# Two-layer hybrid linear-attention and differential-attention decoder with product-key expert feed-forward

A Trainium2 kernel in raw Bass, and a series of changes to it. Each change is traced through the code, then its result is given.

The sequence of 512 rows is cut into four 128-row tiles, and two layers give eight steps, followed by an `end` step. In a step TensorE, VectorE and ScalarE run the mixer stages of one tile and, where `TAILS` names tiles, the output projection, second norm and expert selection, passing PSUM banks by semaphore counts. The expert work of earlier tiles is threaded between these stages by `PLAN`: GpSimd gathers rows into the 16 slots of `ring`, VectorE's `dot` (`U`) multiplies a row with `n2U`, and ScalarE's `gelu` (`G`), VectorE's `gated_by` (`C`), TensorE's `rows_v` (`V`) and VectorE's `sums_in` (`S`) follow. `N` copies a tile's normed rows into `n2U`. Most VectorE instructions go through `link`, which waits for their own completion, and each of the eight steps ends in `meet`, where VectorE waits for its own drain, ScalarE and TensorE before it raises `step_go`.

## The inputs

The reference program's inputs, by name, type and shape:

~~~text
x: float32 [1, 512, 1024]
rel_bias: float32 [32, 4]
attn_norm: float32 [2, 1024]
w_in: float32 [2, 1024, 3592]
gdn_conv: float32 [2, 4, 1536]
gdn_a_log: float32 [2, 4]
gdn_dt_bias: float32 [2, 4]
gdn_out_norm: float32 [2, 128]
sc_conv: float32 [2, 3, 256]
diff_q_norm: float32 [2, 32]
diff_k_norm: float32 [2, 32]
diff_lambda: float32 [2, 4, 32]
diff_subln: float32 [2, 64]
w_out: float32 [2, 1024, 1024]
ffn_norm: float32 [2, 1024]
peer_wq: float32 [2, 1024, 2048]
peer_keys: float32 [2, 8, 2, 128, 128]
peer_u: float32 [2, 16384, 1024]
peer_v: float32 [2, 16384, 1024]
~~~

## The kernel

This version passes the check below. Parts that the changes do not touch are left out, as marked.

~~~python
import math
from contextlib import ExitStack
import concourse.bass as bass
import numpy as np
from concourse import mybir
P = 128
D = 1024
SEQ = 512
DEPTH = 2
TILES = SEQ // P
PAIRS = DEPTH * TILES
KC = D // P
EPS = 1e-6
GH = 4
TAPS = 4
SC_TAPS = 3
IN_W = 3592
C_Z, C_B, C_A, C_SC, C_DQ, C_DV = 1536, 2048, 2052, 2056, 2824, 3336
BLK = IN_W // 8
BUCKETS = 32
MASK_ROW = BUCKETS
ROWS_OH = 64
MASKED = -1e30
GW = 1024
STRIP = 512
STRIP_IN = 640
EXPERTS = 16384
TOPK = 16
PH = 8
K = PH * TOPK
UNIT = 4
HALF = K // 2
NV = HALF // UNIT
SLOTS = 16
LEVELS = 7
WSLOTS = 4
PG, PA, P_CW, P_SW, P_ON, P_QG, P_SUB, P_NA, P_DT, P_LAM = 0, 1024, 1032, 1080, 1086, 1214, 1278, 1342, 1346, 1350
P_W = 1351
MODE = ("solo", "follow") + ("lead", "follow") * 3
FRONT = {0: (0,), 2: (2, 3), 4: (4, 5), 6: (6, 7)}
BACK = {0: (1,)}
TAILS = {0: (0,), 1: (1,), 2: (), 3: (2, 3), 4: (), 5: (4, 5), 6: (), 7: (6, 7)}
def front_of(t):
    return FRONT.get(t, ())
def back_of(t):
    return BACK.get(t, ())
def order_of_banks(t):
    front, out = front_of(t), []
    out += [f"nT{i}.{k}" for k in front for i in range(2)]
    out += [f"pj{b}.{k}" for b in range(4) for k in front]
    out += [f"xT{i}.{t}" for i in range(3)]
    out += [f"pj{b}.{k}" for b in range(4, 8) for k in front]
    out += [f"{n}.{t}" for n in
            ["sT0", "sT1", "gcum", "grow"]
            + ["cN0", "cN1", "cN2", "qhT", "khT", "kbT", "kk", "qk", "qgT", "X0"]
            + [f"{n}{m}" for m in range(1, LEVELS - 1) for n in ("X", "D", "DT")] + ["dT", "X6", "DT6"]
            + ["wT", "vn", "oo", "sn", "lg00", "lg01", "yT", "lg10", "lg11"]
            + [n for h in range(2) for n in (f"aT{h}", f"lg{h+2}0", f"lg{h+2}1", f"pv{h}")] + ["aT2", "pv2", "aT3", "pv3", "zT"]]
    tails = TAILS[t]
    out += [f"op{i}.{k}" for i in range(2) for k in tails]
    out += [f"mT{i}.{k}" for k in tails for i in range(2)]
    out += [f"wq{i}.{k}" for i in range(4) for k in tails]
    out += [f"{n}{i}.{k}" for k in tails for n in ("qT", "sc") for i in range(4)]
    out += [f"nT{i}.{k}" for k in back_of(t) for i in range(2)]
    out += [f"pj{b}.{k}" for b in range(8) for k in back_of(t)]
    return out
def weights_of(t):
    out = []
    if front_of(t):
        out += [("pj", b, front_of(t)) for b in range(8)]
    if TAILS[t]:
        out += [("op", b, TAILS[t]) for b in range(2)] + [("wq", b, TAILS[t]) for b in range(4)]
    if back_of(t):
        out += [("pj", b, back_of(t)) for b in range(8)]
    return out
BANKS = 4
WEIGHTS = [(t, kind, b, who) for t in range(PAIRS) for kind, b, who in weights_of(t)]
FIRST_ITEM = {(kind, b, k): 2 * i for i, (t, kind, b, who) in enumerate(WEIGHTS) for k in who}
PRODUCT = {f"{kind}{b}.{who[-1]}": 2 * i + 2 for i, (t, kind, b, who) in enumerate(WEIGHTS)}
ALL_BANKS = [n for t in range(PAIRS) for n in order_of_banks(t)]
BANK = {n: (i % BANKS, i // BANKS + 1) for i, n in enumerate(ALL_BANKS)}
FULL = {}
_seen = [0] * BANKS
for _i, _n in enumerate(ALL_BANKS):
    _seen[_i % BANKS] += _n not in PRODUCT
    FULL[_n] = _seen[_i % BANKS]
TIMES = {"mx_ready": LEVELS, "eg_ready": 3, "gate_arg": 2, "g_ready": 2, "lg_ready": 8, "exp_ready": 8, "attn_ready": 4,
         "gates_arg": 2, "gates_exp": 2, "gelu_ready": 2, "gated": 2, "coef_ready": 2, "idx_ready": 2, "idxR_ready": 2}
def nth(name, k, i=1):
    return TIMES.get(name, 1) * k + i
SELECT = "sc:G r0:V r1:V r2:CV r3:V r5:V r9:V r11:V r13:V r15:V r17:V r20:V r21:V "
LEAD = ("n0:RR n1:U8 pj0:U7 pj1:U7 pj2:U7 pj3:U7 xT:U pj4:U5 pj5:U5 pj6:U5 pj7:U5 conv:U3 cN:U2 kbT:U2G X0:U2 L1:U3C L2:U3V L3:U3V L4:U3V L5:U3V L6:U3V "
        "vn:U6V sn:U3V y:UV at1:U6V2 at2:U6V2 at3:U6V2 pv3:U6V2 turn:U10G ")
FOLLOW = ("n0:NCRVVU4 pj0:U4V pj1:U4V pj2:U4V pj3:U4V xT:U2V pj4:U4V pj5:U4V pj6:U4V pj7:U4V conv:U3V cN:U3V kbT:U3V X0:U3V L1:U3V L2:U3 L3:U3S L4:U3R L5:U2G L6:U2 "
          "vn:U5C sn:U2V y:UV at1:U5V2 at2:U5V2 at3:U5V2 pv3:U4V op0:U8 op1:U8 nm:U wq0:U6 wq1:U6 wq2:U6 wq3:G sc:CNV "
          "r0:V r1:V r2:V r3:V r5:V r7:V r9:V r11:V r13:V r15:V r17:V r20:V r21:V s0:V s1:V s3:V s5:V s7:V s9:V s11:V s13:V s15:V turn:S ")
PLAN = {
    0: "turn:N",
    1: "n0:RU6 pj0:U4 pj1:U4 pj2:U4 pj3:U4 xT:U3 pj4:U3 pj5:U3 pj6:U3 pj7:U3 conv:U3 cN:U3 kbT:U3 X0:U3 "
       "L1:U4 L2:U4 L3:U4 L4:U4 L5:U3G L6:U2 wT:C vn:U2V sn:UV y:V at1:U5V at2:U5V at3:U5V pv3:U5V op0:U8R op1:U5V nm:U2 "
       "wq0:U5 wq1:U5 wq2:U5 wq3:U5 " + SELECT + "turn:N",
    2: "n0:R n1:U6 pj0:U3V pj1:U3V pj2:U3V pj3:U3V xT:U pj4:U3V pj5:U3V pj6:U3V pj7:U3V conv:U2V cN:UV kbT:U2V X0:UV L1:U3 L2:U3 L3:U2 L4:U2 L5:U2 L6:US "
       "vn:U4R sn:U2 y:U at1:U4 at2:U4G at3:U4C pv3:U4",
    3: "n0:U3 pj0:U pj1:UV pj2:U pj3:U xT: pj4:UV pj5:U pj6:U pj7:U conv:UV cN:U kbT:UV X0:U L1:U L2:UV L3:U L4:UV L5:U L6:U vn:U2V sn:U y:U at1:U2 at2:U2V at3:U2 pv3:U "
       "op0:U6 op1:U6 nm:U wq0:U4 wq1:U3 wq2:U3 wq3:G sc:CN r0:V r1:V r2:V r3:V r5:V r7:V r9:V r11:V r13:V r15:V r17:V r20:V r21:V "
       "s0:V s1:V s3:V s5:V s7:V s9:V s11:V s13:V s15:V s17:V s20:V turn:S",
    4: LEAD, 5: FOLLOW, 6: LEAD, 7: FOLLOW,
    8: "end:RR" + "U64" + "GU4C" + "U4V" * 15 + "NGVRU4C" + "U4V" * 15 + "GVSRU4C" + "U4V" * 15 + "GVC" + "V16S",
}
def each(kinds):
    out, number = [], ""
    for c in kinds + " ":
        if c.isdigit():
            number += c
            continue
        out += out[-1:] * (int(number or 1) - 1)
        number = ""
        out += [c] * (c != " ")
    return out
def schedule():
    out, row = {}, 0
    per_tile = {"U": K, "V": 2 * NV, "R": 2, "G": 2, "C": 2, "S": 1, "N": 1}
    n = dict.fromkeys(per_tile, 0)
    for t in range(PAIRS + 1):
        out[t] = []
        for part in PLAN[t].split():
            where, kinds = part.split(":")
            for kind in each(kinds):
                out[t].append((where, kind, n[kind] // per_tile[kind], n[kind] % per_tile[kind], row))
                n[kind] += 1
                row += {"U": 1, "V": UNIT}.get(kind, 0)
    assert all(n[k] == PAIRS * per_tile[k] for k in n), n
    return out
ORDER = schedule()
ROWS = [(kind, k, n) for t in ORDER for _, kind, k, n, _ in ORDER[t] for _ in range({"U": 1, "V": UNIT}.get(kind, 0))]
QUARTER = P // UNIT
WBUFS = 4
AHEAD = 2
def build(nc, x, rel_bias, attn_norm, w_in, gdn_conv, gdn_a_log, gdn_dt_bias, gdn_out_norm, sc_conv, diff_q_norm,
          diff_k_norm, diff_lambda, diff_subln, w_out, ffn_norm, peer_wq, peer_keys, peer_u, peer_v,
          bucket_onehot, out, strip_scr, keys_scr, par_scr, proj_scr):
    f32, i32, u32 = mybir.dt.float32, mybir.dt.int32, mybir.dt.uint32
    ALU = mybir.AluOpType
    ACT = mybir.ActivationFunctionType
    AX = mybir.AxisListType.X
    ctx = ExitStack()
    with ctx:
        def sb(name, cols, dt=f32):
            return ctx.enter_context(nc.sbuf_tensor(name, [P, cols], dt))
        def sem(name):
            return ctx.enter_context(nc.semaphore(name))
        hbuf = sb("hbuf", TILES * D)
        ring = sb("ring", SLOTS * D)
        par1, lam2, taps, sctaps, keys_in = ring[:, 0:P_W], ring[:, 2368:2624], ring[:, 2688:4224], ring[:, 4224:4480], ring[:, 4480:8576]
        bucket_of, bias_of, bias_wide, sketch, keys_out = ring[:, 8576:9600], ring[:, 9600:9604], ring[:, 9664:10176], ring[:, 10240:10896], ring[:, 12288:16384]
        wring = sb("wring", WSLOTS * 2048)
# ... lines 157 to 159 left out
        proj, projB = sb("proj", IN_W), sb("projB", IN_W)
        par = sb("par", P_W)
        state = sb("state", GH * P)
        strip = sb("strip", 4 * STRIP)
# ... lines 164 to 179 left out
        work = [ctx.enter_context(nc.psum_tensor(f"work{b}", [P, 512], f32)) for b in range(BANKS)]
        accs = ctx.enter_context(nc.psum_tensor("accs", [P, D], f32))
        n2U = ctx.enter_context(nc.psum_tensor("n2U", [P, D], f32))
        acc = [accs[:, 512 * c:512 * c + 512] for c in range(2)]
        idle = acc + [n2U[:, 512 * c:512 * c + 512] for c in range(2)]
        S = {n: sem(n) for n in (
# ... lines 186 to 193 left out
        row_in = [sem(f"row{r}") for r in range(SLOTS)]
        usedU, usedV, idx_ready, idxR_ready, blocks_ready = sem("usedU"), sem("usedV"), sem("idx_ready"), sem("idxR_ready"), sem("blocks_ready")
        wrow = [sem(f"weights{i}") for i in range(WSLOTS)]
        w_used = sem("w_used")
# ... lines 198 to 204 left out
        def v3(ap, b, c):
            return ap.rearrange("p (b c) -> p b c", b=b, c=c)
        def rep(ap, axis, n):
            s = list(ap.shape)
            return ap.unsqueeze(axis).to_broadcast(s[:axis] + [n] + s[axis:])
        def layer(j):
            return j // TILES
        def cut(ap, size, i):
            return ap[:, i * size:(i + 1) * size]
        conv_x, conv_y, sT, xs, tapv = ar[:, 0:1572], ar[:, 1572:3108], ar[:, 3108:3876], ar[:, 3876:4136], ar[:, 4136:5672]
        sq, kb, qhT, khT, kbT, qgT = ar[:, 0:1024], ar[:, 1024:1536], ar[:, 1536:2048], ar[:, 2048:2560], ar[:, 2560:3072], ar[:, 3072:3584]
        et, lt, xm, mxa = ar[:, 3584:4096], ar[:, 4096:4608], ar[:, 4608:5120], ar[:, 5120:5632]
        mxb, tm = ar[:, 0:512], ar[:, 512:1024]
        ttm = proj[:, 0:512]
        gbc, nwT, vnew, osb = proj[:, 0:512], kbT, xm, mxa
        qn, kn, vb = proj[:, 0:512], proj[:, 512:1024], proj[:, 1024:1536]
        nTk = ar[:, 3108:4132]
# ... lines 222 to 224 left out
        def best_of(k):
            return raw(k)[:, 2816:2944]
# ... lines 227 to 238 left out
        def wslot(i, n):
            s = (i % WSLOTS) * 2048
            return wring[:, s:s + 4 * n].rearrange("p (k n) -> p k n", k=4)
        def steps(step):
            for t in range(PAIRS):
                step(t)
            step(PAIRS)
        def raw(k):
            return (proj, projB)[k % 2]
        def n2(k):
            return (n2A, n2B)[k % 2]
        def mixed(k, kc):
            if k % 2 == 0:
                return nT[:, kc * P:(kc + 1) * P]
            return yscB[:, (kc - 4) * P:(kc - 3) * P] if kc in (4, 5) else ar[:, kc * P:(kc + 1) * P]
        def normed(k, kc):
            return (nT[:], mTB)[k % 2][:, kc * P:(kc + 1) * P]
        def par_of(l):
            return (par[:], par1)[l]
        def halves(ap, c):
            return ap[:, HALF * c:HALF * c + HALF].rearrange("p (j q) -> p q j", q=UNIT)
        def quarter(i):
            return slice(QUARTER * i, QUARTER * i + QUARTER)
        def columns(c, o):
            return slice(HALF * c + NV * o, HALF * c + NV * o + NV)
        def row_count(row):
            return 16 * (row // SLOTS + 1)
        def keys_wide(k):
            return P * (k % TILES + 1)
# ... lines 268 to 309 left out
        def _(pool):
            n = [0]
            def link(ins):
                n[0] += 1
                ins.then_inc(pro_pool, 1)
                pool.wait_ge(pro_pool, n[0])
# ... lines 316 to 343 left out
            def slot_free(row):
# ... lines 345 to 350 left out
                seen[kind] = done
                pool.wait_ge({"U": usedU, "V": usedV}[kind], done)
                pool.sem_inc(drained_tick, 1)
            def gather(table, idx, row):
                s = row % SLOTS
                nc.gpsimd.indirect_dma_start(ring[:, s * D:(s + 1) * D], None, table, bass.IndirectOffsetOnAxis(ap=idx, axis=0)).then_inc(row_in[s], 16)
# ... lines 357 to 373 left out
        def _(act):
# ... lines 375 to 386 left out
            def got(name, dst):
                empty(name, dst, 512)
# ... lines 389 to 394 left out
            def root(n):
                roots[0] += 1
                act.wait_ge(S["var_ready"], roots[0])
                nc.scalar.activation(sd[:, 0:n], var[:, 0:n], ACT.Sqrt).then_inc(S["sd_ready"], 1)
# ... lines 399 to 406 left out
            def blocks_to(k, q):
                for i in range(q if q % NV == 0 else q + AHEAD, min(q + AHEAD, q // NV * NV + NV - 1) + 1):
                    coef_blocks(k, i)
            def first_norm(k, src, junk_at):
                nc.scalar.activation(junk_at, src, ACT.Square, accum_out=ssq[:, 0:1]).then_inc(S["ssq1_ready"], 1)
                root(1)
# ... lines 413 to 506 left out
            def stage_t(t, mix):
                tails = TAILS[t]
                mix("op0")
                mix("op1")
                act.wait_ge(w_used, PRODUCT[f"op1.{tails[-1]}"])
                if t == 0:
                    act.wait_ge(pro_scr, 16 * 7)
                act.dma_start(keysT, keys_scr[layer(t):layer(t) + 1].rearrange("o p n -> p (o n)")).then_inc(S["keys_loaded"], 16)
                mix("nm")
                for k in tails:
                    act.wait_ge(S["h2_copied"], nth("h2_copied", k))
                    nc.scalar.activation(junk, n2(k)[:], ACT.Square, accum_out=ssq[:, 0:1]).then_inc(S["ssq2_ready"], 1)
                    root(1)
                for k in tails:
                    for i in range(2):
                        got(f"mT{i}.{k}", (mTB if k % 2 else nT[:])[:, 512 * i:512 * i + 512])
                for k in back_of(t):
                    act.wait_ge(pro_rest, 16)
                    first_norm(k, hbuf[:, k * D:(k + 1) * D], projB[:, 0:D])
                    act.wait_ge(S["normed1"], nth("normed1", k))
                for i in range(4):
                    mix(f"wq{i}")
                    for k in tails:
                        got(f"wq{i}.{k}", raw(k)[:, 512 * i:512 * i + 512])
                for k in tails:
                    for i in range(4):
                        got(f"qT{i}.{k}", qTp[:, 512 * i:512 * i + 512])
                    for i in range(4):
                        got(f"sc{i}.{k}", raw(k)[:, 512 * i:512 * i + 512])
                mix("sc")
                def second_out(blocks):
                    for f in back_of(t):
                        for b in blocks:
                            empty(f"pj{b}.{f}", raw(f)[:, b * BLK:(b + 1) * BLK], BLK)
                for f in back_of(t):
                    for i in range(2):
                        got_normed(f"nT{i}.{f}", nT[:, 512 * i:512 * i + 512], i)
                if t == TILES - 1:
                    act.wait_ge(S["normed2"], nth("normed2", t))
                    act.dma_start(par[:], par_scr[1:2].rearrange("o p n -> p (o n)")).then_inc(S["par_loaded"], 16)
                for k in tails:
                    r = "rs"[len(tails) > 1 and k == tails[-1]]
                    for c in range(2):
                        for i in range(8):
                            mix(f"{r}{11 * c + i}")
                        second_out(range(4 * c, 4 * c + 3))
                        act.wait_ge(S["gates_arg"], nth("gates_arg", k, c + 1))
                        b = best_of(k)[:, HALF * c:HALF * c + HALF]
                        nc.scalar.activation(b, b, ACT.Exp).then_inc(S["gates_exp"], 1)
                        for i in range(8, 11):
                            mix(f"{r}{11 * c + i}")
                        second_out(range(4 * c + 3, 4 * c + 4))
# ... lines 559 to 568 left out
            def coefs(k, c):
                act.wait_ge(S["gated"], nth("gated", k, c + 1))
                by_quarter(coefR[:], hid, c).then_inc(S["coef_ready"], 1)
            def gelu(k, c):
                act.wait_ge(usedU, K * k + HALF * (c + 1))
                h = hid[:, HALF * c:HALF * c + HALF]
                nc.scalar.activation(h, h, ACT.Gelu).then_inc(S["gelu_ready"], 1)
            def finish(t):
                if t == TILES - 1:
                    act.wait_ge(S["par_loaded"], 16)
                act.drain().then_inc(act_end, 1)
                act.wait_ge(step_go, t + 2)
                act.sem_inc(met, 1)
# ... lines 582 to 598 left out
            def prepare(name):
                if name == "pj2":
                    exps()
                if name == "conv":
                    strips_out()
                if name in ("at1", "at2"):
                    keys_back(4 * int(name[2]) - 4)
            act.drain().then_inc(act_end, 1)
            act.wait_ge(step_go, 1)
            act.sem_inc(met, 1)
            def step(t):
                def mix(name):
                    if t == 0:
                        prepare(name)
                    for where, kind, k, n, _ in ORDER[t]:
                        if where != name:
                            continue
                        if kind == "V":
                            blocks_to(k, n)
                        if kind == "G":
                            gelu(k, n)
                        if kind == "R":
                            row_numbers(k, n)
                        if kind == "C":
                            coefs(k, n)
                if t == PAIRS:
                    mix("end")
                    return
                front(t, mix)
                stage_a(t, mix)
                if TAILS[t]:
                    stage_t(t, mix)
                mix("turn")
                finish(t)
            steps(step)
        @block.tensor
        def _(pe):
            def fill(name):
                b, o = BANK[name]
                if o > 1:
                    pe.wait_ge(free[b], o - 1)
                return work[b]
            def filled(name, ins):
                ins.then_inc(full[BANK[name][0]], 1)
            def out_of(name):
                b, o = BANK[name]
                pe.wait_ge(free[b], o)
            def flip(name, blocks, cols=P):
                w = fill(name)
                for i, s in enumerate(blocks):
                    ins = nc.tensor.transpose(w[:, i * P:(i + 1) * P], s, ident[:])
                filled(name, ins)
            def blocks(ap, n):
                return [ap[:, i * P:(i + 1) * P] for i in range(n)]
            def heads(name, pairs):
                w = fill(name)
                for i, (l, r) in enumerate(pairs):
# ... lines 656 to 682 left out
            def first_left(k, kc):
                return (nTk if k % 2 else nT[:])[:, kc * P:(kc + 1) * P]
            def stage_a(t, mix):
                k, X, front = t, raw(t), front_of(t)
                mix("n0")
                mix("n1")
                for f in front:
                    pe.wait_ge(S["normed1"], nth("normed1", f))
# ... lines 691 to 695 left out
                for b in range(8):
# ... lines 697 to 699 left out
                    if b == 3:
# ... lines 701 to 703 left out
                        for i in range(3):
                            flip(f"xT{i}.{k}", blocks(X[:, 512 * i:512 * i + 512], 4))
                        mix("xT")
                for f in front:
                    for b in range(4, 8):
                        out_of(f"pj{b}.{f}")
                flip(f"sT0.{k}", blocks(X[:, C_SC:C_SC + 512], 4))
                flip(f"sT1.{k}", blocks(X[:, C_SC + 512:C_SC + 768], 2))
                mix("conv")
                pe.wait_ge(S["g_ready"], nth("g_ready", k))
                w = fill(f"gcum.{k}")
# ... lines 715 to 719 left out
                for i in range(3):
                    flip(f"cN{i}.{k}", blocks(conv_y[:, 512 * i:512 * i + 512], 4))
                mix("cN")
                pe.wait_ge(S["qk_scaled"], nth("qk_scaled", k))
                flip(f"qhT.{k}", blocks(qn, 4))
                flip(f"khT.{k}", blocks(kn, 4))
                pe.wait_ge(S["kb_ready"], nth("kb_ready", k))
                flip(f"kbT.{k}", blocks(kb, 4))
                mix("kbT")
                for n in ("qhT", "khT", "kbT"):
# ... lines 730 to 812 left out
            def stage_t(t, mix):
                tails = TAILS[t]
                for k in tails:
                    out_of(f"yT.{k}")
                    out_of(f"zT.{k}")
                    pe.wait_ge(S["ysc_ready"], nth("ysc_ready", k))
                for i in range(2):
                    product("op", i, tails, mixed, 512)
                    mix(f"op{i}")
                mix("nm")
                for k in tails:
                    pe.wait_ge(S["normed2"], nth("normed2", k))
                    for i in range(2):
                        flip(f"mT{i}.{k}", blocks(n2(k)[:, 512 * i:512 * i + 512], 4))
                for k in tails:
                    for i in range(2):
                        out_of(f"mT{i}.{k}")
                for i in range(4):
                    product("wq", i, tails, normed, 512)
                    mix(f"wq{i}")
                for k in tails:
                    for i in range(4):
                        out_of(f"wq{i}.{k}")
                        flip(f"qT{i}.{k}", blocks(raw(k)[:, 512 * i:512 * i + 512], 4))
                    pe.wait_ge(S["keys_loaded"], 16 * (1 + sum(bool(TAILS[s]) for s in range(t))))
                    for i in range(4):
                        out_of(f"qT{i}.{k}")
                        heads(f"sc{i}.{k}", [(qTp[:, 512 * i + a * P:512 * i + (a + 1) * P], keysT[:, 512 * i + a * P:512 * i + (a + 1) * P]) for a in range(4)])
                mix("sc")
                for f in back_of(t):
                    pe.wait_ge(S["normed1"], nth("normed1", f))
                    for i in range(2):
                        flip(f"nT{i}.{f}", blocks(second[:, 512 * i:512 * i + 512], 4))
                    for i in range(2):
                        out_of(f"nT{i}.{f}")
                    for b in range(8):
                        product("pj", b, (f,), lambda k, kc: nT[:, kc * P:(kc + 1) * P], BLK)
                for r in "rs"[:len(tails)]:
                    for i in range(22):
                        mix(f"{r}{i}")
# ... lines 853 to 892 left out
                def mix(name):
                    if t == 0:
                        prepare(name)
                    for where, kind, k, n, row in ORDER[t]:
                        if where == name and kind == "V":
                            rows_v(k, n, row)
# ... lines 899 to 909 left out
        def _(dve):
            count = {}
            V = nc.vector
            def link(ins, signal="dve_chain"):
                if isinstance(signal, str):
                    count[signal] = count.get(signal, 0) + 1
                    signal = (S[signal], count[signal])
                ins.then_inc(signal[0], 1)
                dve.wait_ge(*signal)
# ... lines 919 to 925 left out
            def emptied(name):
                b, o = BANK[name]
                dve.wait_ge(free[b], o)
# ... lines 929 to 934 left out
            def squares(tmp, ap, n, w):
                link(V.tensor_tensor(tmp, ap, ap, ALU.mult))
                link(V.tensor_reduce(ssq[:, 0:n], v3(tmp, n, w), AX, ALU.add))
            def dot(k, kk, row):
# ... lines 939 to 943 left out
                V.tensor_tensor_reduce(out=rw, in0=rw, in1=n2U[:], scale=1.0, scalar=0.0, op0=ALU.mult, op1=ALU.add,
                                       accum_out=hid[:, kk:kk + 1]).then_inc(usedU, 1)
            def top16(n, w, src, vals, inds, mix, r, o0):
                for part in range(2):
# ... lines 948 to 967 left out
            def stage_a(t, mix):
# ... lines 969 to 971 left out
                if front:
                    link(V.tensor_copy(proj[:, 0:1024], cut(hbuf, D, jj)), "h1_copied")
                mix("n0")
                x3, y3, t3 = v3(conv_x, 12, 131), v3(conv_y, 12, P), v3(tapv, 12, P)
                link(V.tensor_copy(x3[:, :, 0:3], v3(hist[:], 12, 3)))
                for f in front:
# ... lines 978 to 980 left out
                    first_norm(f, at, at)
                mix("n1")
                for b in range(4):
                    mix(f"pj{b}")
                for i in range(3):
                    emptied(f"xT{i}.{k}")
                cw = v3(par[:, P_CW:P_CW + 48], 12, TAPS)
                def tap(t):
                    link(V.tensor_tensor(t3, x3[:, :, t:t + P], rep(cw[:, :, t], 2, P), ALU.mult))
                    link(V.tensor_tensor(y3, y3, t3, ALU.add), "conv_done" if t == TAPS - 1 else "dve_chain")
                link(V.tensor_tensor(y3, x3[:, :, 0:P], rep(cw[:, :, 0], 2, P), ALU.mult))
                tap(1)
                mix("xT")
                mix("pj4")
                if front:
                    emptied(f"pj4.{k}")
                link(V.tensor_tensor(xa, X[:, C_A:C_A + 4], par[:, P_DT:P_DT + 4], ALU.add))
                link(V.tensor_scalar(ga1, xa, -1.0, None, ALU.mult))
                link(V.tensor_tensor(ga1, ga1, xa, ALU.min), "gate_arg")
                tap(2)
                mix("pj5")
                dve.wait_ge(S["gate_exp"], nth("gate_exp", k))
                link(V.tensor_scalar(ga1, ga1, 1.0, None, ALU.add), "gate_arg")
                tap(3)
                mix("pj6")
                dve.wait_ge(S["gate_ln"], nth("gate_ln", k))
                link(V.scalar_tensor_tensor(out=g, in0=xa, scalar=0.0, in1=ga2, op0=ALU.max, op1=ALU.add))
                link(V.tensor_tensor(g, g, par[:, P_NA:P_NA + 4], ALU.mult), "g_ready")
                link(V.tensor_copy(v3(gbc, 4, P), rep(g, 2, P)), "g_ready")
                link(V.memset(hist[:], 0.0) if last else V.tensor_copy(v3(hist[:], 12, 3), x3[:, :, P:P + 3]))
                mix("pj7")
                emptied(f"sT0.{k}")
                emptied(f"sT1.{k}")
                s3, sw = v3(xs, 2, P + 2), v3(par[:, P_SW:P_SW + 6], 2, SC_TAPS)
                ya, yb = v3(tapv[:, 0:256], 2, P), v3(tapv[:, 256:512], 2, P)
                link(V.tensor_copy(s3[:, :, 0:2], v3(shist[:], 2, 2)))
                link(V.tensor_tensor(s3[:, :, 2:P + 2], v3(sT[:, 256:512], 2, P), v3(sT[:, 512:768], 2, P), ALU.mult))
                link(V.tensor_tensor(ya, s3[:, :, 0:P], rep(sw[:, :, 0], 2, P), ALU.mult))
                for i in range(1, SC_TAPS):
                    link(V.tensor_tensor(yb, s3[:, :, i:i + P], rep(sw[:, :, i], 2, P), ALU.mult))
                    link(V.tensor_tensor(ya, ya, yb, ALU.add))
                link(V.tensor_tensor(yscB[:] if k % 2 else nT[:, 512:768], tapv[:, 0:256], sT[:, 0:256], ALU.mult), "ysc_ready")
                link(V.memset(shist[:], 0.0) if last else V.tensor_copy(v3(shist[:], 2, 2), s3[:, :, P:P + 2]))
                mix("conv")
                emptied(f"gcum.{k}")
                link(V.tensor_tensor(gdif, gl, gc, ALU.subtract), "gc_ready")
                w, fr = filled(f"grow.{k}")
                link(V.tensor_tensor(v3(et, 4, P), v3(w[:], 4, P), rep(gc, 2, P), ALU.subtract), fr)
                link(V.tensor_scalar(et, et, 0.0, None, ALU.min), "et_arg")
                mix("cN")
                emptied(f"cN0.{k}")
                emptied(f"cN1.{k}")
                qk = proj[:, 0:1024]
                squares(sq, qk, 8, P)
                root(8, 1.0)
                link(V.tensor_scalar(rstd[:, 0:4], rstd[:, 0:4], P ** -0.5, None, ALU.mult))
                link(V.tensor_tensor(v3(qk, 8, P), v3(qk, 8, P), rep(rstd[:, 0:8], 2, P), ALU.mult), "qk_scaled")
                dve.wait_ge(S["gb_sig"], nth("gb_sig", k))
                link(V.tensor_tensor(v3(kb, 4, P), v3(kn, 4, P), rep(beta, 2, P), ALU.mult), "kb_ready")
                emptied(f"cN2.{k}")
                link(V.tensor_tensor(v3(vb, 4, P), v3(vb, 4, P), rep(beta, 2, P), ALU.mult))
                mix("kbT")
                dve.wait_ge(S["eg_ready"], nth("eg_ready", k, 3))
                filled(f"qhT.{k}")
                link(V.tensor_tensor(v3(qn, 4, P), v3(qn, 4, P), rep(eg, 2, P), ALU.mult), "qg_ready")
                filled(f"kbT.{k}")
                link(V.tensor_tensor(v3(kb, 4, P), v3(kb, 4, P), rep(eg, 2, P), ALU.mult))
                link(V.tensor_tensor(v3(kn, 4, P), v3(kn, 4, P), rep(ed, 2, P), ALU.mult), "kd_ready")
                dve.wait_ge(S["et_ready"], nth("et_ready", k))
                w, fr = filled(f"kk.{k}")
                link(V.tensor_tensor(lt, w[:], et, ALU.mult), fr)
                w, fr = filled(f"qk.{k}")
                link(V.tensor_tensor(et, w[:], et, ALU.mult), fr)
                link(V.tensor_tensor(v3(et, 4, P), v3(et, 4, P), rep(triu[:], 1, 4), ALU.mult), "at_ready")
                def level(m):
                    link(V.scalar_tensor_tensor(out=v3((mxa, mxb)[m % 2], 4, P), in0=rep(depth[:], 1, 4), scalar=m + 1.0, in1=v3(lt, 4, P),
                                                op0=ALU.is_equal, op1=ALU.mult), "mx_ready")
                level(0)
                level(1)
                mix("X0")
                w, fr = filled(f"X0.{k}")
                link(V.tensor_tensor(v3(tm, 4, P), rep(ident[:], 1, 4), v3(w[:], 4, P), ALU.subtract), fr)
                filled(f"qgT.{k}")
                link(V.tensor_tensor(v3(ttm, 4, P), rep(ident[:], 1, 4), v3(mxa, 4, P), ALU.subtract), "TT_ready")
                dqk = X[:, C_DQ:C_DQ + 512]
                for m in range(1, LEVELS):
# ... lines 1067 to 1071 left out
                    if m == 3:
                        root(16, 32)
                        link(V.tensor_tensor(v3(dqk, 16, 32), v3(dqk, 16, 32), rep(rstd[:, 0:16], 2, 32), ALU.mult))
                        d4 = dqk.rearrange("p (a b c) -> p a b c", a=2, b=8)
                        link(V.tensor_tensor(d4, d4, rep(v3(par[:, P_QG:P_QG + 64], 2, 32), 2, 8), ALU.mult), "dqk_ready")
                    if m < LEVELS - 1:
                        w, fr = filled(f"D{m}.{k}")
                        link(V.tensor_tensor(tm, tm, w[:], ALU.subtract), fr)
                    w, fr = filled(f"DT{m}.{k}")
                    link(V.tensor_tensor(ttm, ttm, w[:], ALU.subtract), fr)
                mix("wT")
                mix("vn")
                w, fr = filled(f"sn.{k}")
                link(V.tensor_tensor(v3(state[:], 4, P), v3(state[:], 4, P), rep(egl, 2, P), ALU.mult))
                link(V.tensor_tensor(state[:], state[:], w[:], ALU.add), fr)
                if last:
                    link(V.memset(state[:], 0.0))
                mix("sn")
                emptied(f"oo.{k}")
                squares(dsq, osb, 4, P)
                root(4, P)
                link(V.tensor_tensor(v3(osb, 4, P), v3(osb, 4, P), rep(rstd[:, 0:4], 2, P), ALU.mult))
                link(V.tensor_tensor(v3(osb, 4, P), v3(osb, 4, P), rep(par[:, P_ON:P_ON + P], 1, 4), ALU.mult))
                dve.wait_ge(S["z_silu"], nth("z_silu", k))
                link(V.tensor_tensor(osb, osb, X[:, C_Z:C_Z + 512], ALU.mult), "y_ready")
# ... lines 1097 to 1131 left out
            def stage_t(t, mix):
                tails = TAILS[t]
                for i in range(2):
                    mix(f"op{i}")
                    for k in tails:
                        w, fr = filled(f"op{i}.{k}")
                        hh = hbuf[:, k % TILES * D + 512 * i:k % TILES * D + 512 * i + 512]
                        link(V.tensor_tensor(hh, hh, w[:], ALU.add), fr)
                for k in tails:
                    link(V.tensor_copy(n2(k)[:], cut(hbuf, D, k % TILES)), "h2_copied")
                mix("nm")
                if t == 0:
                    dve.wait_ge(pro_ffn, 32)
                    dve.wait_ge(pro_rest, 16)
                for k in tails:
                    dve.wait_ge(S["ssq2_ready"], nth("ssq2_ready", k))
                    root(1, D)
                    link(V.scalar_tensor_tensor(out=n2(k)[:], in0=n2(k)[:], scalar=rstd[:, 0:1], in1=par[:, PG:PG + D],
                                                op0=ALU.mult, op1=ALU.mult), "normed2")
                for f in back_of(t):
                    first_norm(f, hbuf[:, f * D:(f + 1) * D], second)
                for i in range(4):
                    mix(f"wq{i}")
                mix("sc")
                for k in tails:
                    for c in range(2):
                        select(t, k, c, mix)
            def select(t, k, c, mix):
                r = "rs"[len(TAILS[t]) > 1 and k == TAILS[t][-1]]
                topv, topi, topf = raw(k)[:, 2048:2304], raw(k)[:, 2304:2560].bitcast(u32), raw(k)[:, 2560:2816]
                pos, posx = raw(k)[:, 2944:3072].bitcast(u32), raw(k)[:, 3072:3200].bitcast(u32)
                posf, e0, e1 = raw(k)[:, 3200:3328], raw(k)[:, 3328:3456], raw(k)[:, 3456:3584]
                def part(ap, n):
                    return ap[:, n * c:n * c + n]
                o, hc = 11 * c, slice(PH // 2 * c, PH // 2 * c + PH // 2)
                for i in range(2):
                    emptied(f"sc{2 * c + i}.{k}")
                tv, tf, cd, oh = part(topv, 128), part(topf, 128), part(cand, 1024), part(onehot, 1024)
                bs, ps, px, pf, ea, eb = (part(x, HALF) for x in (best_of(k), pos, posx, posf, e0, e1))
# ... lines 1171 to 1174 left out
                if c == 0:
                    for i in range(4):
                        emptied(f"sc{i}.{TAILS[t][-1]}")
                link(V.tensor_tensor(cd.rearrange("p (h a b) -> p h a b", h=PH // 2, a=TOPK), rep(t4[:, :, 0, :], 3, TOPK), rep(t4[:, :, 1, :], 2, TOPK), ALU.add))
                top16(PH // 2, 256, cd, bs, ps, mix, r, o + 4)
                b3 = v3(bs, PH // 2, TOPK)
                gs, gr = part(gsum, PH // 2), part(grec, PH // 2)
                link(V.tensor_copy(gs, b3[:, :, 0]))
                link(V.tensor_tensor(b3, b3, rep(gs, 2, TOPK), ALU.subtract), "gates_arg")
                o4 = oh.rearrange("p (h k a) -> p h k a", h=PH // 2, k=TOPK)
                for half, e in ((0, ea), (1, eb)):
# ... lines 1186 to 1189 left out
                    link(V.tensor_copy(pf, px))
                    link(V.tensor_tensor(v3(oh, HALF, TOPK), rep(pf, 2, TOPK), rep(iota16[:], 1, HALF), ALU.is_equal))
                    link(V.tensor_tensor(o4, o4, rep(i4[:, :, half, :], 2, TOPK), ALU.mult))
                    link(V.tensor_reduce(e, v3(oh, HALF, TOPK), AX, ALU.add))
                    mix(f"{r}{o + 8 + half}")
# ... lines 1195 to 1200 left out
                link(V.reciprocal(gr, gs))
                link(V.tensor_tensor(v3(part(gateU[k % 2][:], HALF), PH // 2, TOPK), b3, rep(gr, 2, TOPK), ALU.mult))
                mix(f"{r}{o + 10}")
            def sums_in(k):
# ... lines 1205 to 1207 left out
            def gated_by(k, c):
                dve.wait_ge(S["gelu_ready"], nth("gelu_ready", k, c + 1))
                h = slice(HALF * c, HALF * c + HALF)
                link(V.tensor_tensor(hid[:, h], hid[:, h], gateU[k % 2][:, h], ALU.mult), "gated")
            def meet(t):
                dve.drain().then_inc(dve_drained, 1)
                dve.wait_ge(dve_drained, t + 2)
                dve.wait_ge(act_end, t + 2)
                dve.wait_ge(pe_end, t + 2)
                dve.sem_inc(met, 1)
                dve.sem_inc(step_go, 1)
            def step(t):
                def mix(name):
                    if t == 0 and name == "n1":
                        prepare()
                    for where, kind, k, n, row in ORDER[t]:
                        if where != name:
                            continue
                        if kind == "U":
                            dot(k, n, row)
                        if kind == "S":
                            sums_in(k)
                        if kind == "C":
                            gated_by(k, n)
                        if kind == "N":
                            if k:
                                dve.wait_ge(usedU, K * k)
                            link(V.tensor_copy(n2U[:], n2(k)[:]))
                        if kind == "S" and t == PAIRS:
                            dve.sem_inc(out_ready, 1)
                if t == PAIRS:
                    mix("end")
                    return
                stage_a(t, mix)
                if TAILS[t]:
                    stage_t(t, mix)
                mix("turn")
                meet(t)
            n = [0]
            def plink(ins):
                n[0] += 1
                ins.then_inc(pro_chain, 1)
                dve.wait_ge(pro_chain, n[0])
            def prepare():
                plink(V.memset(bias_wide[0:ROWS_OH], 0.0))
                plink(V.memset(bias_wide[MASK_ROW:MASK_ROW + 1], MASKED))
                strict, col, row, xr, sh = sketch[:, 0:128], sketch[:, 128:256].bitcast(i32), sketch[:, 256:384].bitcast(i32), sketch[:, 384:512].bitcast(i32), sketch[:, 512:640]
                for i in range(UNIT):
                    V.tensor_copy(stack[quarter(i), :], ident[quarter(i), quarter(i)])
                plink(V.tensor_copy(iota16[:], sketch[:, 640:656].bitcast(i32)))
                plink(V.tensor_tensor(xr, col, row, ALU.bitwise_xor))
# ... lines 1259 to 1271 left out
                for l in range(DEPTH):
                    pl = par_of(l)
                    plink(V.tensor_copy(v3(pl[:, P_CW:P_CW + 48], 12, TAPS), v3(accs[:, 0:96], 12, 8)[:, :, TAPS * l:TAPS * l + TAPS]))
                    plink(V.tensor_copy(v3(pl[:, P_SW:P_SW + 6], 2, SC_TAPS), v3(accs[:, 128:144], 2, 8)[:, :, SC_TAPS * l:SC_TAPS * l + SC_TAPS]))
                    plink(V.tensor_scalar(pl[:, P_QG:P_QG + 32], pl[:, P_QG:P_QG + 32], 32 ** -0.5, None, ALU.mult))
                    init = 0.8 - 0.6 * math.exp(-0.3 * l)
                    plink(V.tensor_scalar(pl[:, P_SUB:P_SUB + 64], pl[:, P_SUB:P_SUB + 64], 1.0 - init, None, ALU.mult))
                dve.wait_ge(pro_bias, 32)
                V.tensor_copy(v3(bias_wide[0:BUCKETS], 4, P), rep(bias_of[0:BUCKETS], 2, P)).then_inc(pro_dve, 1)
                dve.wait_ge(pro_exp, 3)
                for l in range(DEPTH):
# ... lines 1283 to 1294 left out
_INS = ["x", "rel_bias", "attn_norm", "w_in", "gdn_conv", "gdn_a_log", "gdn_dt_bias", "gdn_out_norm", "sc_conv", "diff_q_norm",
# ... lines 1296 to 1307 left out
def kernel(**inputs):
# ... lines 1309 to 1314 left out
    for name in _INS + ["bucket_onehot"]:
        a = _np.ascontiguousarray(inputs[name] if name in inputs else _bucket_onehot())
        arrays[f"in_{name}"] = a
        args.append(nc.dram_tensor(f"in_{name}", a.shape, _mybir.dt.from_np(a.dtype), kind="ExternalInput").ap())
    args.append(nc.dram_tensor("out_0", (1, SEQ, D), _mybir.dt.float32, kind="ExternalOutput").ap())
    args.append(nc.dram_tensor("strip_scr", (4, P, GW), _mybir.dt.float32).ap())
    args.append(nc.dram_tensor("keys_scr", (DEPTH, P, 2048), _mybir.dt.float32).ap())
    args.append(nc.dram_tensor("par_scr", (DEPTH, P, P_W), _mybir.dt.float32).ap())
    args.append(nc.dram_tensor("proj_scr", (P, IN_W), _mybir.dt.float32).ap())
# ... lines 1324 to 1327 left out
~~~

## The check

Each version is built for the chip and then run in the instruction-level simulator with its race detector on. The run must end, and the outputs must be finite and agree with the reference within bounds. A version can fail by a data race (a PSUM bank conflict among them), a semaphore race, a deadlock, NaN or inf, wrong values, a read of memory that it has not written, or a refusal by the build. The simulator fills memory that was never written with NaN and refuses most reads of bytes that still belong to an earlier tile.

## Change 1, to the kernel above

~~~diff
--- before.py
+++ after.py
@@ -35,11 +35,11 @@
 LEVELS = 7
 WSLOTS = 4
 PG, PA, P_CW, P_SW, P_ON, P_QG, P_SUB, P_NA, P_DT, P_LAM = 0, 1024, 1032, 1080, 1086, 1214, 1278, 1342, 1346, 1350
-P_W = 1351
+P_W = 1352
 MODE = ("solo", "follow") + ("lead", "follow") * 3
 FRONT = {0: (0,), 2: (2, 3), 4: (4, 5), 6: (6, 7)}
 BACK = {0: (1,)}
-TAILS = {0: (0,), 1: (1,), 2: (), 3: (2, 3), 4: (), 5: (4, 5), 6: (), 7: (6, 7)}
+TAILS = {t: (t,) for t in range(PAIRS)}
 def front_of(t):
     return FRONT.get(t, ())
 def back_of(t):
@@ -88,35 +88,21 @@
          "gates_arg": 2, "gates_exp": 2, "gelu_ready": 2, "gated": 2, "coef_ready": 2, "idx_ready": 2, "idxR_ready": 2}
 def nth(name, k, i=1):
     return TIMES.get(name, 1) * k + i
-SELECT = "sc:G r0:V r1:V r2:CV r3:V r5:V r9:V r11:V r13:V r15:V r17:V r20:V r21:V "
-LEAD = ("n0:RR n1:U8 pj0:U7 pj1:U7 pj2:U7 pj3:U7 xT:U pj4:U5 pj5:U5 pj6:U5 pj7:U5 conv:U3 cN:U2 kbT:U2G X0:U2 L1:U3C L2:U3V L3:U3V L4:U3V L5:U3V L6:U3V "
-        "vn:U6V sn:U3V y:UV at1:U6V2 at2:U6V2 at3:U6V2 pv3:U6V2 turn:U10G ")
-FOLLOW = ("n0:NCRVVU4 pj0:U4V pj1:U4V pj2:U4V pj3:U4V xT:U2V pj4:U4V pj5:U4V pj6:U4V pj7:U4V conv:U3V cN:U3V kbT:U3V X0:U3V L1:U3V L2:U3 L3:U3S L4:U3R L5:U2G L6:U2 "
-          "vn:U5C sn:U2V y:UV at1:U5V2 at2:U5V2 at3:U5V2 pv3:U4V op0:U8 op1:U8 nm:U wq0:U6 wq1:U6 wq2:U6 wq3:G sc:CNV "
-          "r0:V r1:V r2:V r3:V r5:V r7:V r9:V r11:V r13:V r15:V r17:V r20:V r21:V s0:V s1:V s3:V s5:V s7:V s9:V s11:V s13:V s15:V turn:S ")
+SELECT = "sc:G r0:V r1:V r2:CV r3:V r5:V r9:V r11:V r13:V r15:V r17:V r20:V r21:V turn:N "
+LEAD = ("n0:R n1:UUUUUUUU pj0:UUUUUUU pj1:UUUUUUUV pj2:UUUUUUU pj3:UUUUUUUV xT:U pj4:UUUU pj5:UUUUV pj6:UUUUV pj7:UUUUUUUUU conv:V "
+        "cN:UV kbT:UV X0:V L1:UUUV L2:UV L3:UV L4:UGV L5:U L6:UUS wT:C vn:UUUUUV sn:V y:V at1:UUUUUV at2:UUUUUV at3:UUUUU pv3:UUUUU op0:UUUUUUUUR op1:UUUUUV nm:U "
+        "wq0:UUUUUU wq1:UUUUUV wq2:UUUUU wq3:UUUUV " + SELECT)
+FOLLOW = ("n0:RUUUUUUV pj0:UUUU pj1:UUUU pj2:UUUU pj3:UUUU xT:UUV pj4:UU pj5:UUV pj6:UU pj7:UUV conv:UUV cN:UUV kbT:UUV "
+          "X0:UUV L1:UUUV L2:UU L3:UUV L4:UU L5:UUV L6:UUU vn:UUUUUUU sn:UUUV y:GSC at1:UUUUVV at2:UUUUUVV at3:UUUUUVV pv3:UUUUU op0:UUUUUUUUURV op1:UUUUUU nm:UU "
+          "wq0:UUUUUUU wq1:UUUUUUU wq2:UUUUUUU wq3:UUUUUUUV " + SELECT)
 PLAN = {
     0: "turn:N",
-    1: "n0:RU6 pj0:U4 pj1:U4 pj2:U4 pj3:U4 xT:U3 pj4:U3 pj5:U3 pj6:U3 pj7:U3 conv:U3 cN:U3 kbT:U3 X0:U3 "
-       "L1:U4 L2:U4 L3:U4 L4:U4 L5:U3G L6:U2 wT:C vn:U2V sn:UV y:V at1:U5V at2:U5V at3:U5V pv3:U5V op0:U8R op1:U5V nm:U2 "
-       "wq0:U5 wq1:U5 wq2:U5 wq3:U5 " + SELECT + "turn:N",
-    2: "n0:R n1:U6 pj0:U3V pj1:U3V pj2:U3V pj3:U3V xT:U pj4:U3V pj5:U3V pj6:U3V pj7:U3V conv:U2V cN:UV kbT:U2V X0:UV L1:U3 L2:U3 L3:U2 L4:U2 L5:U2 L6:US "
-       "vn:U4R sn:U2 y:U at1:U4 at2:U4G at3:U4C pv3:U4",
-    3: "n0:U3 pj0:U pj1:UV pj2:U pj3:U xT: pj4:UV pj5:U pj6:U pj7:U conv:UV cN:U kbT:UV X0:U L1:U L2:UV L3:U L4:UV L5:U L6:U vn:U2V sn:U y:U at1:U2 at2:U2V at3:U2 pv3:U "
-       "op0:U6 op1:U6 nm:U wq0:U4 wq1:U3 wq2:U3 wq3:G sc:CN r0:V r1:V r2:V r3:V r5:V r7:V r9:V r11:V r13:V r15:V r17:V r20:V r21:V "
-       "s0:V s1:V s3:V s5:V s7:V s9:V s11:V s13:V s15:V s17:V s20:V turn:S",
-    4: LEAD, 5: FOLLOW, 6: LEAD, 7: FOLLOW,
-    8: "end:RR" + "U64" + "GU4C" + "U4V" * 15 + "NGVRU4C" + "U4V" * 15 + "GVSRU4C" + "U4V" * 15 + "GVC" + "V16S",
+    1: "n0:RUUUUUU pj0:UUUU pj1:UUUU pj2:UUUU pj3:UUUU xT:UUU pj4:UUU pj5:UUU pj6:UUU pj7:UUU conv:UUU cN:UUU kbT:UUU X0:UUU "
+       "L1:UUUU L2:UUUU L3:UUUU L4:UUUU L5:UUUG L6:UU wT:C vn:UUV sn:UV y:V at1:UUUUUV at2:UUUUUV at3:UUUUUV pv3:UUUUUV op0:UUUUUUUUR op1:UUUUUV nm:UU "
+       "wq0:UUUUU wq1:UUUUU wq2:UUUUU wq3:UUUUU " + SELECT,
+    2: LEAD, 3: FOLLOW, 4: LEAD, 5: FOLLOW, 6: LEAD, 7: FOLLOW,
+    8: "end:R" + "UUUUUV" * 12 + "UUUUGUUUUSRUUUUC" + "UUUUV" * 14 + "GVVC" + "V" * 16 + "S",
 }
-def each(kinds):
-    out, number = [], ""
-    for c in kinds + " ":
-        if c.isdigit():
-            number += c
-            continue
-        out += out[-1:] * (int(number or 1) - 1)
-        number = ""
-        out += [c] * (c != " ")
-    return out
 def schedule():
     out, row = {}, 0
     per_tile = {"U": K, "V": 2 * NV, "R": 2, "G": 2, "C": 2, "S": 1, "N": 1}
@@ -125,7 +111,7 @@
         out[t] = []
         for part in PLAN[t].split():
             where, kinds = part.split(":")
-            for kind in each(kinds):
+            for kind in kinds:
                 out[t].append((where, kind, n[kind] // per_tile[kind], n[kind] % per_tile[kind], row))
                 n[kind] += 1
                 row += {"U": 1, "V": UNIT}.get(kind, 0)
@@ -628,7 +614,6 @@
                 stage_a(t, mix)
                 if TAILS[t]:
                     stage_t(t, mix)
-                mix("turn")
                 finish(t)
             steps(step)
         @block.tensor
@@ -1016,8 +1001,8 @@
                 link(V.tensor_copy(s3[:, :, 0:2], v3(shist[:], 2, 2)))
                 link(V.tensor_tensor(s3[:, :, 2:P + 2], v3(sT[:, 256:512], 2, P), v3(sT[:, 512:768], 2, P), ALU.mult))
                 link(V.tensor_tensor(ya, s3[:, :, 0:P], rep(sw[:, :, 0], 2, P), ALU.mult))
-                for i in range(1, SC_TAPS):
-                    link(V.tensor_tensor(yb, s3[:, :, i:i + P], rep(sw[:, :, i], 2, P), ALU.mult))
+                for t in range(1, SC_TAPS):
+                    link(V.tensor_tensor(yb, s3[:, :, t:t + P], rep(sw[:, :, t], 2, P), ALU.mult))
                     link(V.tensor_tensor(ya, ya, yb, ALU.add))
                 link(V.tensor_tensor(yscB[:] if k % 2 else nT[:, 512:768], tapv[:, 0:256], sT[:, 0:256], ALU.mult), "ysc_ready")
                 link(V.memset(shist[:], 0.0) if last else V.tensor_copy(v3(shist[:], 2, 2), s3[:, :, P:P + 2]))
@@ -1230,8 +1215,6 @@
                         if kind == "C":
                             gated_by(k, n)
                         if kind == "N":
-                            if k:
-                                dve.wait_ge(usedU, K * k)
                             link(V.tensor_copy(n2U[:], n2(k)[:]))
                         if kind == "S" and t == PAIRS:
                             dve.sem_inc(out_ready, 1)
~~~

The change widens `P_W` to 1352, runs one tail per step under a rewritten `PLAN`, rebinds `t` in a VectorE loop, and removes ScalarE's `mix("turn")` and the `usedU` wait. Two things are to be checked: whether every column of `par` and `par1` is written before a transfer through `par_scr` reads it, and whether each `n2U` copy follows the previous tile's last `dot`.

The field constants own the columns up to 1350: `P_LAM` is the last field and ends at 1351, the kernel's `P_W`. With `P_W = 1352`, `par1` is `ring[:, 0:1352]`, and `act.dma_start(par[:], par_scr[1:2].rearrange("o p n -> p (o n)"))` brings back all 1352 columns of the second layer's set. No field lies at column 1351. A gather into slot 1 covers ring columns 1024 to 2047, but it also destroys `par1` from `PA` onward, so the transfer out of `par1` has to precede it and reads column 1351 of `ring` unwritten.

Steps 1 to 7 hold 128 `U` each. In step t the `C` at `r2` waits for `gelu_ready`, raised after `usedU` reaches 128t, and `N` stands later, at `turn`. The copies are ordered.

The rebinding leaves `stage_a`'s `t` at 2 after the loop, even in step 0; `mix` uses the `t` of `step`. A chip would only carry stale bytes that no field names; the simulator refuses the read.

Verdict: it reads memory that it has not written, or goes out of bounds.

Result: the version read memory that it had not written, or went out of bounds.

~~~text
RuntimeError: Attempt to read data for sbuf tensor ring (id: 7) accessed memory that's partially uninitialized
~~~

## Change 2, to the kernel above

~~~diff
--- before.py
+++ after.py
@@ -39,7 +39,7 @@
 MODE = ("solo", "follow") + ("lead", "follow") * 3
 FRONT = {0: (0,), 2: (2, 3), 4: (4, 5), 6: (6, 7)}
 BACK = {0: (1,)}
-TAILS = {0: (0,), 1: (1,), 2: (), 3: (2, 3), 4: (), 5: (4, 5), 6: (), 7: (6, 7)}
+TAILS = {t: (t,) for t in range(PAIRS)}
 def front_of(t):
     return FRONT.get(t, ())
 def back_of(t):
@@ -88,35 +88,21 @@
          "gates_arg": 2, "gates_exp": 2, "gelu_ready": 2, "gated": 2, "coef_ready": 2, "idx_ready": 2, "idxR_ready": 2}
 def nth(name, k, i=1):
     return TIMES.get(name, 1) * k + i
-SELECT = "sc:G r0:V r1:V r2:CV r3:V r5:V r9:V r11:V r13:V r15:V r17:V r20:V r21:V "
-LEAD = ("n0:RR n1:U8 pj0:U7 pj1:U7 pj2:U7 pj3:U7 xT:U pj4:U5 pj5:U5 pj6:U5 pj7:U5 conv:U3 cN:U2 kbT:U2G X0:U2 L1:U3C L2:U3V L3:U3V L4:U3V L5:U3V L6:U3V "
-        "vn:U6V sn:U3V y:UV at1:U6V2 at2:U6V2 at3:U6V2 pv3:U6V2 turn:U10G ")
-FOLLOW = ("n0:NCRVVU4 pj0:U4V pj1:U4V pj2:U4V pj3:U4V xT:U2V pj4:U4V pj5:U4V pj6:U4V pj7:U4V conv:U3V cN:U3V kbT:U3V X0:U3V L1:U3V L2:U3 L3:U3S L4:U3R L5:U2G L6:U2 "
-          "vn:U5C sn:U2V y:UV at1:U5V2 at2:U5V2 at3:U5V2 pv3:U4V op0:U8 op1:U8 nm:U wq0:U6 wq1:U6 wq2:U6 wq3:G sc:CNV "
-          "r0:V r1:V r2:V r3:V r5:V r7:V r9:V r11:V r13:V r15:V r17:V r20:V r21:V s0:V s1:V s3:V s5:V s7:V s9:V s11:V s13:V s15:V turn:S ")
+SELECT = "sc:G r0:V r1:V r2:CV r3:V r5:V r9:V r11:V r13:V r15:V r17:V r20:V r21:V turn:N "
+LEAD = ("n0:R n1:UUUUUUUU pj0:UUUUUUU pj1:UUUUUUUV pj2:UUUUUUU pj3:UUUUUUUV xT:U pj4:UUUU pj5:UUUUV pj6:UUUUV pj7:UUUUUUUUU conv:V "
+        "cN:UV kbT:UV X0:V L1:UUUV L2:UV L3:UV L4:UGV L5:U L6:UUS wT:C vn:UUUUUV sn:V y:V at1:UUUUUV at2:UUUUUV at3:UUUUU pv3:UUUUU op0:UUUUUUUUR op1:UUUUUV nm:U "
+        "wq0:UUUUUU wq1:UUUUUV wq2:UUUUU wq3:UUUUV " + SELECT)
+FOLLOW = ("n0:RUUUUUUV pj0:UUUU pj1:UUUU pj2:UUUU pj3:UUUU xT:UUV pj4:UU pj5:UUV pj6:UU pj7:UUV conv:UUV cN:UUV kbT:UUV "
+          "X0:UUV L1:UUUV L2:UU L3:UUV L4:UU L5:UUV L6:UUU vn:UUUUUUU sn:UUUV y:GSC at1:UUUUVV at2:UUUUUVV at3:UUUUUVV pv3:UUUUU op0:UUUUUUUUURV op1:UUUUUU nm:UU "
+          "wq0:UUUUUUU wq1:UUUUUUU wq2:UUUUUUU wq3:UUUUUUUV " + SELECT)
 PLAN = {
     0: "turn:N",
-    1: "n0:RU6 pj0:U4 pj1:U4 pj2:U4 pj3:U4 xT:U3 pj4:U3 pj5:U3 pj6:U3 pj7:U3 conv:U3 cN:U3 kbT:U3 X0:U3 "
-       "L1:U4 L2:U4 L3:U4 L4:U4 L5:U3G L6:U2 wT:C vn:U2V sn:UV y:V at1:U5V at2:U5V at3:U5V pv3:U5V op0:U8R op1:U5V nm:U2 "
-       "wq0:U5 wq1:U5 wq2:U5 wq3:U5 " + SELECT + "turn:N",
-    2: "n0:R n1:U6 pj0:U3V pj1:U3V pj2:U3V pj3:U3V xT:U pj4:U3V pj5:U3V pj6:U3V pj7:U3V conv:U2V cN:UV kbT:U2V X0:UV L1:U3 L2:U3 L3:U2 L4:U2 L5:U2 L6:US "
-       "vn:U4R sn:U2 y:U at1:U4 at2:U4G at3:U4C pv3:U4",
-    3: "n0:U3 pj0:U pj1:UV pj2:U pj3:U xT: pj4:UV pj5:U pj6:U pj7:U conv:UV cN:U kbT:UV X0:U L1:U L2:UV L3:U L4:UV L5:U L6:U vn:U2V sn:U y:U at1:U2 at2:U2V at3:U2 pv3:U "
-       "op0:U6 op1:U6 nm:U wq0:U4 wq1:U3 wq2:U3 wq3:G sc:CN r0:V r1:V r2:V r3:V r5:V r7:V r9:V r11:V r13:V r15:V r17:V r20:V r21:V "
-       "s0:V s1:V s3:V s5:V s7:V s9:V s11:V s13:V s15:V s17:V s20:V turn:S",
-    4: LEAD, 5: FOLLOW, 6: LEAD, 7: FOLLOW,
-    8: "end:RR" + "U64" + "GU4C" + "U4V" * 15 + "NGVRU4C" + "U4V" * 15 + "GVSRU4C" + "U4V" * 15 + "GVC" + "V16S",
+    1: "n0:RUUUUUU pj0:UUUU pj1:UUUU pj2:UUUU pj3:UUUU xT:UUU pj4:UUU pj5:UUU pj6:UUU pj7:UUU conv:UUU cN:UUU kbT:UUU X0:UUU "
+       "L1:UUUU L2:UUUU L3:UUUU L4:UUUU L5:UUUG L6:UU wT:C vn:UUV sn:UV y:V at1:UUUUUV at2:UUUUUV at3:UUUUUV pv3:UUUUUV op0:UUUUUUUUR op1:UUUUUV nm:UU "
+       "wq0:UUUUU wq1:UUUUU wq2:UUUUU wq3:UUUUU " + SELECT,
+    2: LEAD, 3: FOLLOW, 4: LEAD, 5: FOLLOW, 6: LEAD, 7: FOLLOW,
+    8: "end:R" + "UUUUUV" * 12 + "UUUUGUUUUSRUUUUC" + "UUUUV" * 14 + "GVVC" + "V" * 16 + "S",
 }
-def each(kinds):
-    out, number = [], ""
-    for c in kinds + " ":
-        if c.isdigit():
-            number += c
-            continue
-        out += out[-1:] * (int(number or 1) - 1)
-        number = ""
-        out += [c] * (c != " ")
-    return out
 def schedule():
     out, row = {}, 0
     per_tile = {"U": K, "V": 2 * NV, "R": 2, "G": 2, "C": 2, "S": 1, "N": 1}
@@ -125,7 +111,7 @@
         out[t] = []
         for part in PLAN[t].split():
             where, kinds = part.split(":")
-            for kind in each(kinds):
+            for kind in kinds:
                 out[t].append((where, kind, n[kind] // per_tile[kind], n[kind] % per_tile[kind], row))
                 n[kind] += 1
                 row += {"U": 1, "V": UNIT}.get(kind, 0)
@@ -1230,8 +1216,6 @@
                         if kind == "C":
                             gated_by(k, n)
                         if kind == "N":
-                            if k:
-                                dve.wait_ge(usedU, K * k)
                             link(V.tensor_copy(n2U[:], n2(k)[:]))
                         if kind == "S" and t == PAIRS:
                             dve.sem_inc(out_ready, 1)
~~~

The change runs one tile's tail in every step, rewrites `PLAN` without repeat counts to match, and removes the `usedU` wait before the copy into `n2U`. Two things are to be checked: whether each copy into `n2U` stays ordered after the previous tile's last `dot`, and whether `sums_in` for both tiles of a pair precedes the next layer's front reading their `hbuf` columns.

Steps 1 to 7 hold exactly 128 `U` each, the last at `wq3`, so step t issues all dots of tile t − 1. That tile's second `G` stands at `sc`: ScalarE runs `act.wait_ge(usedU, K * k + HALF * (c + 1))` with k = t − 1 and c = 1, which is 128t, before it raises `gelu_ready`. VectorE's `C` at `r2` waits in `gated_by` for `gelu_ready` at 2t. `N` stands at `turn`, after `r2`, so each copy into `n2U` follows a wait that covers the previous tile's last `dot`. Tile 0's copy has no dots before it.

Step 1 holds 20 `V` and steps 2 to 7 hold 32 each. Tile 0's 32nd falls at `L4` of step 2, before `S` at `L6`; tile 1's falls at `sn` of step 3, before `S` at `y`. Steps 4 and 5 repeat this for tiles 2 and 3. `FRONT` reads columns of tiles 0 and 1 in step 4, and of 2 and 3 in step 6. `meet` waits for VectorE's drain before `step_go`, so the sums land first.

Verdict: it passes the check.

Result: the version passed the check.

## Change 3, on top of change 2

~~~diff
--- before.py
+++ after.py
@@ -614,7 +614,6 @@
                 stage_a(t, mix)
                 if TAILS[t]:
                     stage_t(t, mix)
-                mix("turn")
                 finish(t)
             steps(step)
         @block.tensor
@@ -1216,6 +1215,8 @@
                         if kind == "C":
                             gated_by(k, n)
                         if kind == "N":
+                            if k:
+                                dve.wait_ge(usedU, K * k)
                             link(V.tensor_copy(n2U[:], n2(k)[:]))
                         if kind == "S" and t == PAIRS:
                             dve.sem_inc(out_ready, 1)
~~~

The change removes `mix("turn")` from ScalarE's step and restores VectorE's wait on `usedU` before the copy into `n2U` for every tile but the first. Two things are to be checked: whether `PLAN` places no ScalarE work at `turn`, and whether all `K * k` increments of `usedU` come from `dot` calls issued before the wait that needs them.

The only `turn` entries are step 0's `"turn:N"` and the one that closes `SELECT`, used by steps 1 to 7; each places a single `N`. ScalarE's `mix` acts on `V`, `G`, `R` and `C` and has no branch for `N`. In step 0 it also calls `prepare("turn")`, which tests for `pj2`, `conv`, `at1` and `at2` and so emits nothing. Dropping `mix("turn")` from ScalarE's step therefore removes no instruction.

The restored wait for tile k stands at `turn` of step k and asks for `usedU` at 128k. Steps 1 to k each issue 128 dots, one increment apiece, and the last of them stands at `wq3`, before `sc`, `select` and `turn` in VectorE's own program. None of those dots lies behind the wait. The `C` at `r2` of the same step has already waited for `gelu_ready` at 2k, which ScalarE raises only after its own wait for `usedU` at K(k − 1) + 2 · 64 = 128k. The count is thus reached before VectorE comes to the new wait, which cannot block.

Verdict: it passes the check.

Result: the version passed the check.

## Change 4, to the kernel above

~~~diff
--- before.py
+++ after.py
@@ -1230,8 +1230,6 @@
                         if kind == "C":
                             gated_by(k, n)
                         if kind == "N":
-                            if k:
-                                dve.wait_ge(usedU, K * k)
                             link(V.tensor_copy(n2U[:], n2(k)[:]))
                         if kind == "S" and t == PAIRS:
                             dve.sem_inc(out_ready, 1)
~~~

The change removes the wait on `usedU` that VectorE makes before copying `n2(k)` into `n2U`, and leaves `PLAN` as it was. Two things are to be checked: whether the `N` in the `end` part, placed before its neighbouring `G`, is ordered after the last `dot` that reads `n2U`, and whether each earlier `N` follows a wait that covers the previous tile's dots.

Steps 1 to 7 issue 768 dots, tiles 0 to 5, so `end` opens with tile 6: `U64`, then `U4` before `C`, then fifteen `U4V`, which is 64 + 4 + 60 = 128. The next entry is `N` for tile 7, ahead of `G`. On VectorE `V` emits nothing, so the copy into `n2U` comes straight after the `dot` with `kk` = 127, which reads `in1=n2U[:]`. That `dot` only does `.then_inc(usedU, 1)`; it is not linked, and VectorE no longer waits for it before the copy. The `gelu` that waits for all 128 stands behind `N`. The Trainium skill, "VectorE: DVE Perf Modes", calls the flush between ops a start-to-start gap, not a data fence. The copy's write to `n2U` races with that read.

The earlier copies hold. In step 1 `N` at `turn` follows `C` at `r2`; in steps 3, 5 and 7 `N` at `sc` follows a `C` that waits for `gelu_ready` covering all 128 dots. `N` at `n0` of steps 5 and 7 follows `meet`, which waits for VectorE's drain. Only the one in `end` is uncovered.

Verdict: it fails with a data race.

Result: the version failed with a data race.

~~~text
RaceCondition: Single-core race (core 0)
WRITE(n2U) without proper synchronization with prior op READ(n2U) which is DVE instruction #4156, but this WRITE is only synchronized with DVE instructions through #4141.
Prior Instruction I-26497 : DVE TENSOR_TENSOR_REDUCE wait:S[row7]>=1728 out=[dt.float32@ring_set+7168:[[16384, 128], [1, 1024]], dt.float32@hid_set+127:[[128, 128], [1, 1]]] in=[dt.float32@ring_set+7168:[[16384, 128], [1, 1024]], dt.float32@n2U_set:[[1024, 128], [1, 1024]], 0, 1] isa_opcode=174 verify=True op_name=TENSOR_TENSOR_REDUCE rd1_en=True subdim=0 shape=CustomDveShape.TTSS imm2=0.0 row=2 perf_max=0 stateful=False 
Current Instruction I-26498 : DVE TensorCopy out=[dt.float32@n2U_set:[[1024, 128], [1, 1024]]] in=[dt.float32@n2B_set:[[1024, 128], [1, 1024]]]  update:S[dve_chain]++1
~~~
